# A change to a kernel

A Trainium2 kernel in raw Bass. Each change is traced through the code before it is run; then its result is given, and at the end why.

## The inputs

From the reference program:

~~~python
D_MODEL = 1024
BATCH = 1
SEQ = 512
DEPTH = 2
CHUNK = 64
Q_BLOCK = 128
HEAD_DIM = 64
MIX_HEADS = D_MODEL // HEAD_DIM
A_HEADS = MIX_HEADS // 2
A_KV_HEADS = 2
A_GROUP = A_HEADS // A_KV_HEADS
A_WINDOW = 128
A_BACK = A_WINDOW // CHUNK - 1
B_HEADS = MIX_HEADS - A_HEADS
B_BACK = 8
REL_CLIP = 256
REL_TABLE = 2 * REL_CLIP + 1
C_HEADS = MIX_HEADS // 2
D_HEADS = MIX_HEADS - C_HEADS
INDEX_HEADS = 4
INDEX_DIM = 64
INDEX_TOPK = 256
FF_HIDDEN = ((8 * D_MODEL + 3 * 256 - 1) // (3 * 256)) * 256
N_EVEN = (DEPTH + 1) // 2
N_ODD = DEPTH // 2
ATTN_SCALE = HEAD_DIM ** -0.5
INDEX_SCALE = (INDEX_DIM * INDEX_HEADS) ** -0.5
RMS_EPS = 1e-6
AB_SIZES = (A_HEADS * HEAD_DIM, A_KV_HEADS * HEAD_DIM, A_KV_HEADS * HEAD_DIM,
            B_HEADS * HEAD_DIM, B_HEADS * HEAD_DIM, B_HEADS * HEAD_DIM)
AB_IN = sum(AB_SIZES)
CD_IN = sum(CD_SIZES)
AB_OUT = (A_HEADS + B_HEADS) * HEAD_DIM
CD_OUT = (C_HEADS + D_HEADS) * HEAD_DIM
_drawn_inputs = setup_inputs
def setup_inputs(seed: int = 0) -> dict:
    key = jax.random.key(seed)
    ks = jax.random.split(key, 23)
    nrm = lambda k, shape, s: jax.random.normal(k, shape, jnp.float32) * s
    gain = lambda k, shape: 1.0 + 0.05 * jax.random.normal(k, shape, jnp.float32)
    return {
        'x': nrm(ks[0], (BATCH, SEQ, D_MODEL), 1.0),
        'c': nrm(ks[1], (BATCH, D_MODEL), 1.0),
        'ada_w': nrm(ks[2], (DEPTH, D_MODEL, 6 * D_MODEL), 0.5 * D_MODEL ** -0.5),
        'ada_b': nrm(ks[3], (DEPTH, 6 * D_MODEL), 0.01),
        'mix_norm_g': gain(ks[4], (DEPTH, D_MODEL)),
        'ffn_norm_g': gain(ks[5], (DEPTH, D_MODEL)),
        'ab_w_in': nrm(ks[6], (N_EVEN, D_MODEL, AB_IN), D_MODEL ** -0.5),
        'ab_w_out': nrm(ks[7], (N_EVEN, AB_OUT, D_MODEL), AB_OUT ** -0.5),
        'a_q_norm': gain(ks[8], (N_EVEN, HEAD_DIM)),
        'a_k_norm': gain(ks[9], (N_EVEN, HEAD_DIM)),
        'a_sink': nrm(ks[10], (N_EVEN, A_HEADS), 1.0),
        'b_q_norm': gain(ks[11], (N_EVEN, HEAD_DIM)),
        'b_k_norm': gain(ks[12], (N_EVEN, HEAD_DIM)),
        'b_rel_bias': nrm(ks[13], (N_EVEN, B_HEADS, REL_TABLE), 0.5),
        'cd_w_in': nrm(ks[14], (N_ODD, D_MODEL, CD_IN), D_MODEL ** -0.5),
        'cd_w_out': nrm(ks[15], (N_ODD, CD_OUT, D_MODEL), CD_OUT ** -0.5),
        'c_q_norm': gain(ks[16], (N_ODD, HEAD_DIM)),
        'c_k_norm': gain(ks[17], (N_ODD, HEAD_DIM)),
        'c_forget_bias': 3.0 + nrm(ks[18], (N_ODD, C_HEADS), 0.5),
        'd_q_norm': gain(ks[19], (N_ODD, HEAD_DIM)),
        'd_k_norm': gain(ks[20], (N_ODD, HEAD_DIM)),
        'ffn_w_gate_up': nrm(ks[21], (DEPTH, D_MODEL, 2 * FF_HIDDEN), D_MODEL ** -0.5),
        'ffn_w_down': nrm(ks[22], (DEPTH, FF_HIDDEN, D_MODEL), FF_HIDDEN ** -0.5),
    }
def setup_inputs(seed=0):
    import zlib
    import numpy as np
    out = dict(_drawn_inputs(seed))
    spreads = {}
    factors = {'ada_b': 3.128,
     'mix_norm_g': 2.777,
     'a_q_norm': 8.0,
     'a_k_norm': 8.0,
     'a_sink': 3.679,
     'b_q_norm': 8.0,
     'b_k_norm': 8.0,
     'b_rel_bias': 3.861,
     'c_q_norm': 8.0,
     'c_k_norm': 8.0,
     'c_forget_bias': 3.013,
     'd_q_norm': 8.0,
     'd_k_norm': 8.0}
    for name, (base, spread) in spreads.items():
        noise = np.random.default_rng([zlib.crc32(name.encode()), seed]).standard_normal(out[name].shape)
        drawn = base * np.exp(spread * noise) if base else spread * noise
        out[name] = __import__('jax').numpy.asarray(drawn.astype(out[name].dtype))
    for name, factor in factors.items():
        out[name] = (out[name] * factor).astype(out[name].dtype)
    return out
~~~

## The kernel

This version passes the check below. Parts that the changes do not touch are left out, as marked.

~~~python
from contextlib import ExitStack
import numpy as np
import concourse.bass as bass
from concourse import mybir
F32 = mybir.dt.float32
F32R = mybir.dt.float32r
BF16 = mybir.dt.bfloat16
I32 = mybir.dt.int32
ALU = mybir.AluOpType
ACT = mybir.ActivationFunctionType
AX = mybir.AxisListType
P = 128
D = 1024
S = 512
KC = D // P
TT = S // P
HD = 64
CHUNK = 64
FF = 2816
FT = FF // P
HALF = (12, 10)
AB_IN, CD_IN = 2304, 2508
IN_W = (AB_IN, CD_IN)
IN_SLOTS = (9, 10)
SLOT_BASE = (0, IN_SLOTS[0] + 4 + FT + 16)
REL = 256
RELW = 640
BIG = 1e30
OUT_OF_REACH = -1e38
TAKEN = -3.4e38
TOPK = 128
EPS = 1e-6
QA, KA, VA, QB, KB, VB = 0, 512, 640, 768, 1280, 1792
QC, KCOL, VC, FC, QD, KD, VD, QI, KI, WI = 0, 512, 1024, 1536, 1544, 2056, 2120, 2184, 2440, 2504
NORMED = (((QA, 10, 0), (QB, 16, 10)), ((QC, 16, 0), (QD, 9, 16)))
NSTAT = 26
class Group:
    def __init__(self, kind, qcol, qstat, kcol, kstat, vcol, qgain, kgain):
        self.kind, self.qcol, self.qstat, self.kcol, self.kstat = kind, qcol, qstat, kcol, kstat
        self.vcol, self.qgain, self.kgain = vcol, qgain, kgain
        self.own_keys = kind in "BC"
GROUPS = ((Group("A", QA, 0, KA, 8, VA, 8, 9), Group("B", QB, 10, KB, 18, VB, 10, 11)),
          (Group("C", QC, 0, KCOL, 8, VC, 12, 13), Group("D", QD, 16, KD, 24, VD, 14, 15)))
PAIRS, HEADS, UNITS = 8, 16, 64
# ... lines 45 to 61 left out
    def __init__(self, what, buf, h, col, stat, gain, pair, step):
        self.what, self.buf, self.h = what, buf, h
        self.col, self.stat, self.gain = col, stat, gain
        self.pair, self.step = pair, step
        self.n = 0
# ... lines 67 to 82 left out
JOBS = (layer_jobs(0), layer_jobs(1))
for number, each in enumerate(JOBS[0] + JOBS[1]):
    each.n = number
BLOCKS = (tuple(range(9)), (8, 9, 6, 7, 0, 1, 2, 3, 4, 5))
INDEX_COLS = (KI, QI, QI + HD, QI + 2 * HD, QI + 3 * HD)
INDEX_TURNS = {(2, 1): 0, (2, 2): 1, (2, 3): 2, (3, 0): 3, (3, 1): 4}
INDEX_PRODUCTS = {(3, 2): (1, 0), (3, 3): (1, 2), (4, 0): (2, 0), (4, 1): (2, 2), (4, 2): (3, 0),
                  (4, 3): (3, 2)}
TOP_K_SLOTS = {4: (0, 5), 5: (5, 13), 6: (13, 21), 7: (21, 29), 8: (29, 34), 9: (34, 39)}
TOP_K_LATE = 39
STATS = ({(8, 0): (0, 1), (8, 1): (2,), (8, 2): (3,)},
         {(8, 0): (0,), (8, 2): (1,), (9, 0): (2,), (9, 2): (3,)})
FORGET_SLOT, CUM_AT = 4, (5, 3)
SPREAD = {(6, 0): 0, (6, 1): 1, (6, 2): 2, (6, 3): 3, (7, 0): 4, (7, 1): 5, (7, 2): 6, (7, 3): 7}
SCALE_LAG, TURN_LAG, OUT_LAG, VALUES_LAG, O_HI_LAG, O_LO_LAG = 1, 3, 3, 8, 9, 10
LAY_AHEAD = 3
STEPS = UNITS + O_LO_LAG
DIAGS = 4
RING, SCORE_W = 5, 514
ROUNDS = TOPK // 8
W_FREE, RAW_FREE, ADA_FREE, ACC_FREE, PEV_FREE = 2, 2, 8, 2, 4
GA_FREE, GHI_FREE, GLO_FREE = 2, 2, 2
def build_program(nc, x, c, ada_w, ada_b, mix_norm_g, ffn_norm_g, ab_w_in, ab_w_out, a_q_norm,
# ... lines 106 to 109 left out
    with ctx:
        arena = nc.alloc_sbuf_tensor("arena", [P, 52000], F32)
        del arena
        base = [16640]
        def at(name, shape, dt=F32, offset=None):
            size = int(np.prod(shape[1:])) * (2 if dt == BF16 else 4)
            if offset is None:
                offset = base[0]
                base[0] += (size + 63) // 64 * 64
            t = nc.alloc_sbuf_tensor_at(name, shape, dt, offset=offset)
            return t, offset
        def sb(name, shape, dt=F32, offset=None):
            return at(name, shape, dt, offset)[0]
# ... lines 123 to 142 left out
        PT = [sb(f"PT{i}", [P, TT, S], offset=hlo_at + 8192 * i) for i in range(2)]
        U = base[0]
# ... lines 145 to 154 left out
        TRI = sb("TRI", [P, 896], offset=U + TT * CD_IN * 4)
        SEL = sb("SEL", [8, 8, P], offset=U + TT * CD_IN * 4 + 3584)
# ... lines 157 to 163 left out
        DS_OFF = (0, 128, 384, 768)
# ... lines 165 to 170 left out
        AD = sb("AD", [P, S])
        AW = sb("AW", [P, 256])
# ... lines 173 to 210 left out
        psum = [ctx.enter_context(nc.psum_tensor(f"bank{i}", [P, 512], F32)) for i in range(8)]
        rel_scratch = nc.dram_tensor("rel_scratch", (8, RELW), F32, kind="Internal").ap()
        def sem(name):
            return ctx.enter_context(nc.semaphore(name))
# ... lines 215 to 296 left out
        OUT_BASE = [SLOT_BASE[l] + IN_SLOTS[l] for l in range(2)]
        GU_BASE = [[OUT_BASE[l] + 4, OUT_BASE[l] + 4 + HALF[0] + 8] for l in range(2)]
        DN_BASE = [[GU_BASE[l][0] + HALF[0], GU_BASE[l][1] + HALF[1]] for l in range(2)]
        N_SMALL = 6 + 1 + 16 + 2
        IN_BASE = (0, IN_SLOTS[0])
        ALL_EV = [4 * (IN_BASE[l] + IN_SLOTS[l]) + PEV_FREE for l in range(2)]
        IX_EV = 4 * (IN_BASE[1] + 2) + PEV_FREE
        def in_width(l, j):
            return min(256, IN_W[l] - 256 * j)
        def in_slot_width(l, i):
            return KC * in_width(l, BLOCKS[l][i]) if i < IN_SLOTS[l] else 2048
        def out_parts(l, pair):
            g, p = GROUPS[l][pair // 4], pair % 4
            hi = projR[l][:, :, g.qcol + P * p:g.qcol + P * p + P]
            if g.own_keys:
                return hi, projR[l][:, :, g.kcol + P * p:g.kcol + P * p + P]
            lo = (loA if g.kind == "A" else loD)[:, p, :]
            return hi, lo.rearrange("p (t c) -> p t c", t=TT)
        def out_bank(pair):
            return psum[4 if pair % 2 == 0 else 7]
        X_BASE = (0, 8, 24, 32)
# ... lines 318 to 320 left out
            def first_panel(p):
                src = ada_w[0].rearrange("(k p) c -> p k c", p=P)
                for half in range(2):
                    sp.dma_start(ada_first[p][half][:, :, :],
                                 src[:, 4 * half:4 * half + 4, 512 * p:512 * p + 512])\
                        .then_inc(first_in[p], 16)
# ... lines 327 to 348 left out
            def load(n, parity, dst_src):
                sp.wait_ge(w_lo, n + 1)
                for dst, src in dst_src:
                    sp.dma_start(dst, src).then_inc(raw_in[parity], 16)
            def in_slot(l, col, width, parity):
                dst = raw[parity][:, 0:KC * width].rearrange("p (k c) -> p k c", k=KC)
                src = w_in[l].rearrange("(k p) c -> p k c", p=P)
                return [(dst[:, 4 * a:4 * a + 4, :], src[:, 4 * a:4 * a + 4, bass.ds(col, width)])
                        for a in range(2)]
            def out_slot(l, i, parity):
                dst = raw[parity][:, :].rearrange("p (k c) -> p k c", k=KC)
                src = w_out[l].rearrange("(k p) c -> p k c", p=P)
                return [(dst[:, 4 * a:4 * a + 4, :],
                         src[:, 4 * a:4 * a + 4, 256 * i:256 * i + 256]) for a in range(2)]
            def gu_slot(l, col, parity):
                dst = raw[parity][:, :].rearrange("p (h k c) -> p h k c", h=2, k=KC)
                src = ffn_w_gate_up[l].rearrange("(k p) c -> p k c", p=P)
                return [(dst[:, h], src[:, :, bass.ds(col + FF * h, P)]) for h in range(2)]
            def down_slot(l, half, col, parity):
                n_k = HALF[half]
                row = P * HALF[0] * half
                dst = raw[parity][:, 0:n_k * P].rearrange("p (k c) -> p k c", k=n_k)
                src = ffn_w_down[l, row:row + P * n_k, :].rearrange("(k p) c -> p k c", p=P)
                m = n_k // 2
                return [(dst[:, a * m:a * m + m, :], src[:, a * m:a * m + m, bass.ds(col, P)])
                        for a in range(2)]
# ... lines 375 to 420 left out
            def step(ins):
                n_const[0] += 1
                ins.then_inc(consts, 1)
                pool.wait_ge(consts, n_const[0])
            def ada_load(l, a, col, half):
                pool.wait_ge(ac_step, a * 4 + 4)
                src = ada_w[l].rearrange("(k p) c -> p k c", p=P)
                pool.dma_start(ada[half][:, :, :],
                               src[:, 4 * half:4 * half + 4, bass.ds(col, 512)])\
                    .then_inc(ada_in[half], 16)
# ... lines 431 to 444 left out
            def add_squares(nn):
                for m in range(1, KC - 1):
                    pool.wait_ge(q_sq, 8 * nn + m + 1)
                    if m >= 2:
                        pool.wait_ge(sq_add, 6 * nn + m - 1)
                    nc.gpsimd.tensor_tensor(tmp[0][:, :], tmp[0][:, :], sq[m % 2][:, :],
                                            ALU.add).then_inc(sq_add, 1)
# ... lines 452 to 455 left out
            def lay_out(l, job):
                if job.n >= 2:
                    pool.wait_ge(j_mm, job.n - 1)
                for half in range(2):
                    dst = jn[job.n % 2][:, :, HD * half:HD * half + HD]
                    src = proj[l][:, :, job.col:job.col + HD]
                    ins = nc.gpsimd.tensor_tensor(
                        dst, src, rs[:, :, job.stat:job.stat + 1].to_broadcast([P, TT, HD]),
                        ALU.mult)
                ins.then_inc(j_in, 1)
# ... lines 466 to 514 left out
        def _(act):
# ... lines 516 to 518 left out
            act.sem_inc(g_hi, GHI_FREE)
            def cut_hi(n, b, landed, width):
                act.wait_ge(raw_in[b], landed)
                act.wait_ge(w_used, n + 1)
                nc.scalar.activation(whi[b][:, 0:width], raw[b][:, 0:width], ACT.Copy)\
                    .then_inc(w_hi, 1)
            def landed(n):
                return 32 * (n // 2 + 1)
            def square(nn, m):
                act.wait_ge(x_done, X_BASE[nn] + m + 1)
                if m >= 3:
                    act.wait_ge(sq_add, 6 * nn + m - 2)
                elif nn > 0:
                    act.wait_ge(ss_mm, 2 * nn)
                nc.scalar.activation((tmp[0] if m == 0 else sq[m % 2])[:, :], xT[:, m, :],
                                     ACT.Square).then_inc(q_sq, 1)
            def norm_h(nn, shift, l):
                act.wait_ge(ss_mm, 2 * nn + 2)
                nc.scalar.activation(nsr[:, :], psum[6][:, 0:TT], ACT.Sqrt, bias=epsc[:, 0:1],
                                     scale=1.0 / D).then_inc(n_rt, 1)
                for k in range(KC):
                    act.wait_ge(h_t, 8 * nn + k + 1)
                    nc.scalar.activation(hhi[:, k, :], tmp[k % 2][:, :], ACT.Identity,
                                         bias=mods[:, l, shift + k:shift + k + 1])\
                        .then_inc(h_hi, 1)
            def in_out(l, s, t, width, col):
                if t < 3:
                    act.wait_ge(p_mm, s * 3 + (t + 1))
                else:
                    act.wait_ge(w_used, s + (SLOT_BASE[l] - IN_BASE[l] + 1 + W_FREE))
                nc.scalar.activation(proj[l][:, t, bass.ds(col, width)],
                                     psum[t][:, 0:width], ACT.Copy).then_inc(p_ev, 1)
# ... lines 551 to 553 left out
            for m in range(KC):
                square(0, m)
            cut_hi(0, 0, landed(0), 2048)
            for l in range(2):
                n0, s0 = SLOT_BASE[l], IN_BASE[l]
                norm_h(2 * l, 0, l)
                nst = NORMED[l][1][2] + NORMED[l][1][1]
                if l == 0:
                    with act.Fori(0, 4) as pair_of_slots:
                        i = pair_of_slots * 2
                        for j in range(2):
                            b = (n0 + j + 1) % 2
                            cut_hi(i + (n0 + j + 1), b, i * 16 + landed(n0 + j + 1),
                                   2048)
                            for t in range(TT):
                                in_out(l, i + (s0 + j), t, 256, i * 256 + 256 * j)
                for i in range(8 if l == 0 else 0, IN_SLOTS[l]):
                    cut_hi(n0 + i + 1, (n0 + i + 1) % 2, landed(n0 + i + 1),
                           in_slot_width(l, i + 1))
                    if l == 1 and i == FORGET_SLOT:
                        act.wait_ge(fg_z, 2)
                        nc.scalar.activation(ze[:, :, :], za[:, :, :], ACT.Exp, scale=-1.0)\
                            .then_inc(fg_e, 1)
                        act.wait_ge(fg_e, 1)
                        nc.scalar.activation(za[:, :, :], ze[:, :, :], ACT.Ln,
                                             bias=ones[:, 0:1]).then_inc(fg_l, 1)
                    for t in range(TT):
                        if i == IN_SLOTS[l] - 1 and t == TT - 1:
                            act.wait_ge(st_rd, 4 * l + TT)
                            nc.scalar.activation(rt[:, :, 0:nst], ssq[:, :, 0:nst], ACT.Sqrt,
# ... lines 584 to 599 left out
                                .then_inc(cm_ev, 1)
                        if l == 1 and (i, t) in SPREAD:
                            h = SPREAD[i, t]
                            act.wait_ge(cm_mm, 2 + h)
                            nc.scalar.activation(nck[:, h, :], psum[4 + 3 * (h % 2)][:, :],
                                                 ACT.Copy).then_inc(cm_ev, 1)
                        if l == 1 and (i, t) in INDEX_TURNS:
                            n = INDEX_TURNS[i, t]
                            act.wait_ge(ij_mm, n + 1)
                            dst = ikh if n == 0 else iq[n - 1]
                            nc.scalar.activation(dst[:, :], psum[5 + n % 2][:, :], ACT.Copy)\
                                .then_inc(ij_hi, 1)
                        if l == 1 and (i, t) in INDEX_PRODUCTS:
# ... lines 613 to 615 left out
                                act.wait_ge(ix_mm, u + 1)
                                if u >= 2:
                                    act.wait_ge(ix_ac, u - 1)
                                nc.scalar.activation(sq[h % 2][:, 0:P * (tile + 1)],
                                                     psum[4 + 3 * (h % 2)][:, 0:P * (tile + 1)],
                                                     ACT.Relu).then_inc(ix_rl, 1)
                def part_hi(job):
                    act.wait_ge(j_mm, job.n + 1)
                    if job.pair >= 2:
                        act.wait_ge(sc_mm, UNITS * l + 8 * (job.pair - 1))
                    dst = (qs if job.what == "q" else kh)[job.buf][job.h]
                    gain = (qg8 if job.what == "q" else cols2)[:, job.gain:job.gain + 1]
                    nc.scalar.activation(dst[:, :], psum[5 + job.n % 2][:, :], ACT.Copy,
                                         scale=gain).then_inc(j_hi, 1)
                if l == 0:
                    act.wait_ge(bt_ok, 1)
                def exps(v):
                    u = Unit(l, v)
                    w = u.width + (u.group.kind == "A")
                    act.wait_ge(sc_mx, u.n + 1)
                    nc.scalar.activation(Ssb[:, v % RING, 0:w], Ssb[:, v % RING, 0:w], ACT.Exp,
                                         bias=nm[:, v % RING:v % RING + 1],
                                         accum_out=rsum[:, v % RING:v % RING + 1]).then_inc(sc_ex, 1)
                def probs_out(v):
                    u = Unit(l, v)
                    act.wait_ge(pt_mm, u.n + 1)
                    if u.head >= 2:
                        act.wait_ge(pv_mm, HEADS * l + u.head - 1)
                    nc.scalar.activation(
                        PT[u.h][:, u.first:u.t + 1, P * u.t:P * u.t + P],
                        psum[2 + v % 2][:, 0:u.width].rearrange("p (k c) -> p k c", c=P),
                        ACT.Copy).then_inc(pt_ev, 1)
                def output_hi(pair):
                    act.wait_ge(pv_mm, HEADS * l + 2 * pair + 2)
                    nc.scalar.activation(
                        out_parts(l, pair)[0],
                        out_bank(pair)[:, :].rearrange("p (t c) -> p t c", t=TT),
                        ACT.Copy).then_inc(o_hi, 1)
# ... lines 654 to 666 left out
                for i in range(4):
                    n = OUT_BASE[l] + i
                    cut_hi(n + 1, (n + 1) % 2, landed(n + 1), 2048)
                    for m in (2 * i, 2 * i + 1):
                        square(2 * l + 1, m)
                norm_h(2 * l + 1, 24, l)
                for half in range(2):
                    nh, n0, f0 = HALF[half], GU_BASE[l][half], FT * l + HALF[0] * half
                    def hidden(n, f, b, out_ap):
                        act.wait_ge(w_used, n + (1 + W_FREE))
                        act.wait_ge(g_a, f + 1)
                        nc.scalar.activation(sq[b][:, :], psum[2 * b][:, :], ACT.Silu)\
                            .then_inc(g_si, 1)
                        act.wait_ge(g_a, f + (1 + GA_FREE))
                        nc.scalar.activation(out_ap, tmp[b][:, :], ACT.Copy).then_inc(g_hi, 1)
                    with act.Fori(0, nh // 2 - 1) as pair_of_slots:
                        i = pair_of_slots * 2
                        for j in range(2):
                            b = (n0 + j + 1) % 2
                            cut_hi(i + (n0 + j + 1), b, i * 16 + landed(n0 + j + 1), 2048)
                            hidden(i + (n0 + j), i + (f0 + j), j,
                                   acthi[:, bass.ds(i + j, 1), :])
                    for j in (nh - 2, nh - 1):
                        nxt = 2048 if j < nh - 1 else nh * P
                        cut_hi(n0 + j + 1, (n0 + j + 1) % 2, landed(n0 + j + 1), nxt)
                        hidden(n0 + j, f0 + j, j % 2, acthi[:, j:j + 1, :])
                    n0 = DN_BASE[l][half]
                    squares = l == 0 and half == 1
                    if not squares:
                        with act.Fori(0, 3) as pair_of_slots:
                            i = pair_of_slots * 2
                            for j in range(2):
                                b = (n0 + j + 1) % 2
                                cut_hi(i + (n0 + j + 1), b, i * 16 + landed(n0 + j + 1), nh * P)
                    for j in range(0 if squares else 6, 8):
                        if not (l == 1 and half == 1 and j == 7):
                            cut_hi(n0 + j + 1, (n0 + j + 1) % 2, landed(n0 + j + 1),
                                   nh * P if j < 7 else 2048)
                        if squares:
                            square(2, j)
# ... lines 707 to 712 left out
        def _(dve):
# ... lines 714 to 718 left out
            def link(ins):
                links[0] += 1
                ins.then_inc(dchain, 1)
                dve.wait_ge(dchain, links[0])
            def cut_lo(n, b, width):
                dve.wait_ge(w_hi, n + 1)
                nc.vector.tensor_tensor(wlo[b][:, 0:width], raw[b][:, 0:width],
                                        whi[b][:, 0:width], ALU.subtract).then_inc(w_lo, 1)
            def ada_panel(panel, landed, b, first=False, late=False):
                for half in range(2):
                    if first:
                        dve.wait_ge(first_in[panel], 32)
                    else:
                        dve.wait_ge(ada_in[half], landed)
                    for k in range(4):
                        s = 4 * half + k
                        halves = ada_first[panel] if first else ada
                        src, by = halves[half][:, k, :], cond[:, s:s + 1]
                        dve.wait_ge(ac_step, panel * 8 + (s + ADA_FREE))
                        if s == 0:
                            dve.wait_ge(acc_used, panel + (1 if first or not late else 2))
                            ins = nc.vector.tensor_scalar(acc[b][:, :], src, by, None, ALU.mult)
                        else:
                            ins = nc.vector.scalar_tensor_tensor(
                                out=acc[b][:, :], in0=src, scalar=by, in1=acc[b][:, :],
                                op0=ALU.mult, op1=ALU.add)
                        ins.then_inc(ac_step, 1)
            def take_mods(l, lo, hi, panels):
                dve.wait_ge(acc_used, panels + ACC_FREE)
                link(nc.vector.tensor_tensor(mods[:, l, lo:hi], psum[7][:, lo:hi],
                                             cols1[:, 48 * l + lo:48 * l + hi], ALU.add))
            def take_coef(nn, l, scale, gain):
                link(nc.vector.scalar_tensor_tensor(
                    out=coef[:, nn, :], in0=mods[:, l, scale:scale + 8], scalar=1.0,
                    in1=cols1[:, gain:gain + 8], op0=ALU.add, op1=ALU.mult))
            def inverse(out_ap, root, mean, t1):
                link(nc.vector.reciprocal(out_ap, root))
                link(nc.vector.tensor_tensor(t1, out_ap, out_ap, ALU.mult))
                link(nc.vector.tensor_tensor(t1, t1, mean, ALU.mult))
                link(nc.vector.tensor_scalar(t1, t1, -0.5, 1.5, ALU.mult, ALU.add))
                return nc.vector.tensor_tensor(out_ap, out_ap, t1, ALU.mult)
            def norm_h(nn, l, shift):
                dve.wait_ge(n_rt, nn + 1)
                link(nc.vector.tensor_scalar(nms[:, :], psum[6][:, 0:TT], 1.0 / D, EPS,
                                             ALU.mult, ALU.add))
                link(inverse(nrs[:, :], nsr[:, :], nms[:, :], nnt[:, :]))
                for t in range(TT):
                    ins = nc.vector.tensor_scalar(diag[:, t, :], ident[:, :], nrs[:, t:t + 1],
                                                  None, ALU.mult)
                ins.then_inc(n_dg, 1)
                dve.wait_ge(n_bc, nn + 1)
                def lo(k):
                    dve.wait_ge(h_hi, 8 * nn + k + 1)
                    nc.vector.scalar_tensor_tensor(
                        out=hlo[:, k, :], in0=tmp[k % 2][:, :],
                        scalar=mods[:, l, shift + k:shift + k + 1], in1=hhi[:, k, :],
                        op0=ALU.add, op1=ALU.subtract).then_inc(h_lo, 1)
                for k in range(KC):
# ... lines 777 to 800 left out
            def top_k(r):
                t, q = 1 + r // ROUNDS, r % ROUNDS
                w = P * (t + 1)
                row = dsel[:, DS_OFF[t]:DS_OFF[t] + w]
                if q == 0:
                    link(nc.vector.memset(
                        dsel[0:CHUNK, DS_OFF[t] + w - 64:DS_OFF[t] + w], OUT_OF_REACH))
                nc.vector.max(top8[:, :], row).then_inc(tk, 1)
                dve.wait_ge(tk, 2 * r + 1)
                nc.vector.match_replace(row, top8[:, :], row, TAKEN).then_inc(tk, 1)
                dve.wait_ge(tk, 2 * r + 2)
                if q == ROUNDS - 1:
                    link(nc.vector.tensor_scalar(row, row, 2 * OUT_OF_REACH, BIG,
                                                 ALU.is_gt, ALU.mult))
                    link(nc.vector.tensor_tensor(row, row, AD[:, S - w:S], ALU.add))
# ... lines 816 to 839 left out
            take_coef(0, 0, 8, 96)
            cut_lo(0, 0, 2048)
            for l in range(2):
                n0, s0 = SLOT_BASE[l], IN_BASE[l]
                nst = NORMED[l][1][2] + NORMED[l][1][1]
                norm_h(2 * l, l, 0)
                if l == 0:
                    with dve.Fori(0, 4) as pair_of_slots:
                        i = pair_of_slots * 2
                        for j in range(2):
                            cut_lo(i + (n0 + j + 1), (n0 + j + 1) % 2, 2048)
                            ada_panel(i + (4 + j), i * 16 + 16 * (1 + j), j)
                for i in range(8 if l == 0 else 0, IN_SLOTS[l]):
                    cut_lo(n0 + i + 1, (n0 + i + 1) % 2, in_slot_width(l, i + 1))
                    if l == 1 and i == FORGET_SLOT:
                        dve.wait_ge(p_ev, 4 * (s0 + 3) + PEV_FREE)
                        link(nc.vector.tensor_tensor(
                            zt[:, :, :], proj[1][:, :, FC:FC + 8],
                            fb[:, :].unsqueeze(1).to_broadcast([P, TT, 8]), ALU.add))
                        nc.vector.scalar_tensor_tensor(
# ... lines 860 to 898 left out
                        if (i, t) in INDEX_PRODUCTS:
                            index_scores(*INDEX_PRODUCTS[i, t])
                    for q in range(*TOP_K_SLOTS.get(i, (0, 0))):
                        if q == 0:
                            dve.wait_ge(ix_ac, 12)
                        top_k(q)
                if l == 0:
                    take_mods(0, 16, 48, 12)
                    take_coef(1, 0, 32, 112)
                    nc.vector.memset(scr4[:, 0:1], 0.0).then_inc(mods_done, 1)
                def part_lo(job):
                    dve.wait_ge(j_hi, job.n + 1)
                    rows = slice(HD, P) if job.what == "q" else slice(0, P)
                    hi = (qs if job.what == "q" else kh)[job.buf][job.h][rows, :]
                    lo = (qs if job.what == "q" else kl)[job.buf][job.h][rows, :]
                    src = psum[5 + job.n % 2][rows, :]
                    gain = (qg8 if job.what == "q" else cols2)[rows, job.gain:job.gain + 1]
                    nc.vector.scalar_tensor_tensor(out=lo, in0=src, scalar=gain, in1=hi,
                                                   op0=ALU.mult, op1=ALU.subtract)\
                        .then_inc(j_lo, 1)
# ... lines 919 to 925 left out
                def add_bias(v):
# ... lines 927 to 950 left out
                    nc.vector.tensor_reduce(nm[:, v % RING:v % RING + 1], Ssb[:, v % RING, 0:w],
                                            AX.X, ALU.max, negate=True).then_inc(sc_mx, 1)
                def invert_sum(v):
                    dve.wait_ge(sc_ex, UNITS * l + v + 1)
                    nc.vector.reciprocal(rinv[:, v % RING:v % RING + 1],
                                         rsum[:, v % RING:v % RING + 1]).then_inc(sc_rc, 1)
                def output_lo(pair):
                    dve.wait_ge(o_hi, PAIRS * l + pair + 1)
                    hi, lo = out_parts(l, pair)
                    nc.vector.tensor_tensor(
                        lo, out_bank(pair)[:, :].rearrange("p (t c) -> p t c", t=TT), hi,
                        ALU.subtract).then_inc(o_lo, 1)
# ... lines 963 to 977 left out
                def add_chunk(bank, gate, m, x_ap):
                    nc.vector.scalar_tensor_tensor(
                        out=x_ap, in0=psum[bank][:, :], scalar=mods[:, l, bass.ds(gate + m, 1)]
                        if not isinstance(m, int) else mods[:, l, gate + m:gate + m + 1],
                        in1=x_ap, op0=ALU.mult, op1=ALU.add).then_inc(x_done, 1)
                for i in range(4):
                    n = OUT_BASE[l] + i
                    cut_lo(n + 1, (n + 1) % 2, 2048)
                    dve.wait_ge(y_half, 4 * l + i + 1)
                    add_chunk(4, 16, 2 * i, xT[:, 2 * i, :])
# ... lines 988 to 990 left out
                for half in range(2):
                    nh, n0, f0 = HALF[half], GU_BASE[l][half], FT * l + HALF[0] * half
                    def hidden(n, f, b, hi_ap, lo_ap):
                        dve.wait_ge(g_si, f + 1)
                        dve.wait_ge(g_hi, f + 1)
                        dve.wait_ge(g_lo, f + 1)
                        nc.vector.tensor_tensor(tmp[b][:, :], sq[b][:, :], psum[2 * b + 1][:, :],
                                                ALU.mult).then_inc(g_a, 1)
                        dve.wait_ge(g_hi, f + (1 + GHI_FREE))
                        nc.vector.tensor_tensor(lo_ap, tmp[b][:, :], hi_ap, ALU.subtract)\
                            .then_inc(g_lo, 1)
                    with dve.Fori(0, nh // 2 - 1) as pair_of_slots:
                        i = pair_of_slots * 2
                        for j in range(2):
                            cut_lo(i + (n0 + j + 1), (n0 + j + 1) % 2, 2048)
                            if l == 0 and j == 0:
                                ada_panel(pair_of_slots + (12 + 6 * half),
                                          pair_of_slots * 16 + 16 * (9 + 6 * half), 0, late=True)
                            hidden(i + (n0 + j), i + (f0 + j), j,
                                   acthi[:, bass.ds(i + j, 1), :], actlo[:, bass.ds(i + j, 1), :])
                    for j in (nh - 2, nh - 1):
                        cut_lo(n0 + j + 1, (n0 + j + 1) % 2, 2048 if j < nh - 1 else nh * P)
                        if l == 0 and j == nh - 2:
                            ada_panel(17 + 5 * half, 16 * (14 + 5 * half), 0, late=True)
                        if l == 0 and half == 1 and j == nh - 1:
                            ada_panel(23, 16 * 20, 0, late=True)
                        hidden(n0 + j, f0 + j, j % 2, acthi[:, j:j + 1, :], actlo[:, j:j + 1, :])
                    if l == 0 and half == 1:
                        take_mods(1, 0, 48, 24)
                        take_coef(2, 1, 8, 104)
                        take_coef(3, 1, 32, 120)
                    n0 = DN_BASE[l][half]
                    with dve.Fori(0, 3) as pair_of_slots:
                        i = pair_of_slots * 2
                        for j in range(2):
                            cut_lo(i + (n0 + j + 1), (n0 + j + 1) % 2, nh * P)
                            dve.wait_ge(w_used, i + (n0 + j + 1 + W_FREE))
                            add_chunk(4 + j, 40, i + j, xT[:, bass.ds(i + j, 1), :])
                    for j in (6, 7):
                        if not (l == 1 and half == 1 and j == 7):
                            cut_lo(n0 + j + 1, (n0 + j + 1) % 2, nh * P if j == 6 else 2048)
                        dve.wait_ge(w_used, n0 + j + 1 + W_FREE)
                        add_chunk(4 + j % 2, 40, j, xT[:, j, :])
        @block.tensor
        def _(pe):
            pe.sem_inc(w_used, W_FREE)
            pe.sem_inc(acc_used, ACC_FREE)
            def three(dst, a_hi, a_lo, b_hi, b_lo, first, last):
                nc.tensor.matmul(dst, a_hi, b_hi, start=first, stop=False)
                nc.tensor.matmul(dst, a_hi, b_lo, start=False, stop=False)
                return nc.tensor.matmul(dst, a_lo, b_hi, start=False, stop=last)
            def sum_squares(nn):
                for last, src in enumerate((tmp[0], sq[1])):
                    if last:
                        pe.wait_ge(q_sq, 8 * nn + 8)
                    else:
                        pe.wait_ge(sq_add, 6 * nn + 6)
                    for t in range(TT):
                        ins = nc.tensor.matmul(psum[6][:, t:t + 1], src[:, P * t:P * t + P],
                                               ones[:, 0:1], start=not last and t == 0,
                                               stop=last == 1, skip_group_check=True)
                    ins.then_inc(ss_mm, 1)
            def spread(nn):
                pe.wait_ge(n_dg, nn + 1)
                for t in range(TT):
                    ins = nc.tensor.matmul(psum[5][:, P * t:P * t + P], ones[:, :], diag[:, t, :],
                                           start=True, stop=True)
                ins.then_inc(n_bc, 1)
            def mods_mm(panel, b, col):
                pe.wait_ge(ac_step, panel * 8 + (8 + ADA_FREE))
                for j in range(4):
                    ins = nc.tensor.matmul(psum[7][:, bass.ds(col + j, 1)],
                                           acc[b][:, P * j:P * j + P], ones[:, 0:1],
                                           start=True, stop=True)
                ins.then_inc(acc_used, 1)
# ... lines 1066 to 1084 left out
            for l in range(2):
# ... lines 1086 to 1122 left out
                def accumulate():
                    pe.wait_ge(consts, N_CONST1)
                    pe.wait_ge(fg_n, 1)
                    pe.wait_ge(ix_rl, 12)
                    for t in range(TT):
                        ins = nc.tensor.matmul(psum[4][0:8, :], zt[:, t, :],
                                               TRI[:, 384 - P * t:896 - P * t],
                                               start=t == 0, stop=t == TT - 1)
                    ins.then_inc(cm_mm, 1)
                def spread_head(h):
                    pe.wait_ge(cm_ev, max(h, 1))
                    nc.tensor.matmul(psum[4 + 3 * (h % 2)][:, :], SEL[:, h, :], cumT[:, :],
                                     start=True, stop=True).then_inc(cm_mm, 1)
                def turn_index(m):
                    pe.wait_ge(ij_in, m + 1)
                    if m >= 2:
                        pe.wait_ge(ij_lo, m - 1)
                    for t in range(TT):
                        ins = nc.tensor.transpose(psum[5 + m % 2][:, P * t:P * t + P],
                                                  ijn[m % 2][:, t, :], ident[:, :])
                    ins.then_inc(ij_mm, 1)
                def index_products(t, head):
                    pe.wait_ge(ij_lo, 5)
                    for h in (head, head + 1):
                        u = 4 * (t - 1) + h
                        if u >= 2:
                            pe.wait_ge(ix_rl, u - 1)
                        dst = psum[4 + 3 * (h % 2)][:, 0:P * (t + 1)]
                        query = iq[h][:, P * t:P * t + P]
                        nc.tensor.matmul(dst, query, ikh[:, 0:P * (t + 1)],
                                         start=True, stop=False)
                        nc.tensor.matmul(dst, query, ikl[:, 0:P * (t + 1)],
                                         start=False, stop=True).then_inc(ix_mm, 1)
                project_first(n0, s0, 256)
                if l == 0:
# ... lines 1158 to 1167 left out
                def turn(job):
                    pe.wait_ge(j_in, job.n + 1)
                    if job.n >= 2:
                        pe.wait_ge(j_lo, job.n - 1)
                    for t in range(TT):
                        ins = nc.tensor.transpose(psum[5 + job.n % 2][:, P * t:P * t + P],
                                                  jn[job.n % 2][:, t, :], ident[:, :])
                    ins.then_inc(j_mm, 1)
# ... lines 1176 to 1204 left out
                def turn_probs(v):
                    u = Unit(l, v)
                    pe.wait_ge(sc_dg, u.n + 1)
                    if u.n >= 2:
                        pe.wait_ge(pt_ev, u.n - 1)
                    for k in range(u.t + 1 - u.first):
                        ins = nc.tensor.matmul(psum[2 + v % 2][:, P * k:P * k + P],
                                               Ssb[:, v % RING, P * k:P * k + P],
                                               dg[v % DIAGS][:, :], start=True, stop=True)
                    ins.then_inc(pt_mm, 1)
# ... lines 1215 to 1235 left out
                for v in range(STEPS):
# ... lines 1237 to 1243 left out
                    if 0 <= v - TURN_LAG < UNITS:
                        turn_probs(v - TURN_LAG)
                def chunk(bank, b, nk, cols, parts, late=None):
                    for k in range(nk):
                        if late is not None and k == nk - 1:
                            pe.wait_ge(*late)
                        a = cols(k)
                        hi, lo = parts(k)
                        ins = three(psum[bank][:, :], whi[b][:, a:a + P], wlo[b][:, a:a + P],
                                    hi, lo, k == 0, k == nk - 1)
                    return ins
# ... lines 1255 to 1267 left out
                for half in range(2):
                    nh, n0, f0 = HALF[half], GU_BASE[l][half], FT * l + HALF[0] * half
                    def gate_up(n, f, b, j):
                        pe.wait_ge(w_lo, n + (1 + RAW_FREE))
                        pe.wait_ge(g_a, f + 1)
                        for q in range(2):
                            ins = chunk(2 * j + q, b, KC, lambda k: 1024 * q + P * k,
                                        lambda k: (hhi[:, k, :], hlo[:, k, :]))
                        ins.then_inc(w_used, 1)
                    def gate_up_first(n, f):
                        b = n % 2
                        pe.wait_ge(w_lo, n + (1 + RAW_FREE))
                        pe.wait_ge(g_a, f + 1)
                        for k in range(KC):
                            pe.wait_ge(h_lo, 16 * l + 8 + k + 1)
                            for q in range(2):
                                a = 1024 * q + P * k
                                ins = three(psum[q][:, :], whi[b][:, a:a + P], wlo[b][:, a:a + P],
                                            hhi[:, k, :], hlo[:, k, :], k == 0, k == KC - 1)
                        ins.then_inc(w_used, 1)
                    if half == 0:
                        gate_up_first(n0, f0)
                        with pe.Fori(0, nh // 2 - 1) as pair_of_slots:
                            i = pair_of_slots * 2
                            for j in (1, 2):
                                gate_up(i + (n0 + j), i + (f0 + j), (n0 + j) % 2, j % 2)
                            if l == 0:
                                mods_mm(pair_of_slots + 12, 0, pair_of_slots * 4)
                        gate_up(n0 + nh - 1, f0 + nh - 1, (n0 + nh - 1) % 2, (nh - 1) % 2)
                        if l == 0:
                            mods_mm(17, 0, 4 * 5)
                    else:
                        with pe.Fori(0, nh // 2) as pair_of_slots:
                            i = pair_of_slots * 2
                            for j in range(2):
                                gate_up(i + (n0 + j), i + (f0 + j), (n0 + j) % 2, j)
                            if l == 0:
                                mods_mm(pair_of_slots + 18, 0, pair_of_slots * 4 + 4 * 6)
                        if l == 0:
                            mods_mm(23, 0, 4 * 11)
                    tiles_done = FT * l + HALF[0] * half + nh + GLO_FREE
                    pe.wait_ge(g_lo, tiles_done - 1)
                    n0 = DN_BASE[l][half]
                    def down(n, y, b, j):
                        pe.wait_ge(w_lo, n + (1 + RAW_FREE))
                        pe.wait_ge(x_done, y + 7)
                        chunk(4 + j, b, nh, lambda k: P * k,
                              lambda k: (acthi[:, k, :], actlo[:, k, :]),
                              (g_lo, tiles_done)).then_inc(w_used, 1)
                    y0 = 24 * l + 8 + 8 * half
                    with pe.Fori(0, 4) as pair_of_slots:
                        i = pair_of_slots * 2
                        for j in range(2):
                            down(i + (n0 + j), i + (y0 + j), (n0 + j) % 2, j)
                    if l == 0 and half == 1:
                        sum_squares(2)
            for m in range(KC):
                pe.wait_ge(x_done, 48 + m + 1 if m else 8 + 48)
                if m >= 2:
                    pe.wait_ge(yt_ev, m - 1)
                for t in range(TT):
                    ins = nc.tensor.transpose(psum[m % 2][:, P * t:P * t + P],
                                              xT[:, m, P * t:P * t + P], ident[:, :])
                ins.then_inc(yt_mm, 1)
_INS = ['x', 'c', 'ada_w', 'ada_b', 'mix_norm_g', 'ffn_norm_g', 'ab_w_in', 'ab_w_out', 'a_q_norm',
# ... lines 1333 to 1335 left out
_OUTS = [((1, 512, 1024), 'float32')]
def kernel(**inputs):
# ... lines 1338 to 1343 left out
    for name in _INS:
        a = _np.ascontiguousarray(inputs[name])
        arrays[f"in_{name}_dram"] = a
        args.append(nc.dram_tensor(f"in_{name}_dram", a.shape, _mybir.dt.from_np(a.dtype),
                                   kind="ExternalInput").ap())
    for i, (shape, dtype) in enumerate(_OUTS):
        dt = _mybir.dt.from_np(_np.dtype(dtype))
        args.append(nc.dram_tensor(f"out_{i}_dram", shape, dt, kind="ExternalOutput").ap())
# ... lines 1352 to 1355 left out
~~~

## The check

Each version is built for the chip and then run in the instruction-level simulator with its race detector on. The run must end, and the outputs must be finite and agree with the reference within bounds. A version can fail by a data race, a semaphore race, a deadlock, NaN or inf, wrong values, a read of memory that it has not written, or a refusal by the build. The simulator fills memory that was never written with NaN and refuses most reads of bytes that still belong to an earlier tile.

## Change 1, to the kernel above

~~~diff
--- before.py
+++ after.py
@@ -536,6 +536,8 @@
                 act.wait_ge(ss_mm, 2 * nn + 2)
                 nc.scalar.activation(nsr[:, :], psum[6][:, 0:TT], ACT.Sqrt, bias=epsc[:, 0:1],
                                      scale=1.0 / D).then_inc(n_rt, 1)
+                n = (SLOT_BASE[l] if shift == 0 else GU_BASE[l][0]) + 1
+                cut_hi(n, n % 2, landed(n), in_slot_width(l, 1) if shift == 0 else 2048)
                 for k in range(KC):
                     act.wait_ge(h_t, 8 * nn + k + 1)
                     nc.scalar.activation(hhi[:, k, :], tmp[k % 2][:, :], ACT.Identity,
@@ -562,14 +564,11 @@
                     with act.Fori(0, 4) as pair_of_slots:
                         i = pair_of_slots * 2
                         for j in range(2):
-                            b = (n0 + j + 1) % 2
-                            cut_hi(i + (n0 + j + 1), b, i * 16 + landed(n0 + j + 1),
-                                   2048)
                             for t in range(TT):
                                 in_out(l, i + (s0 + j), t, 256, i * 256 + 256 * j)
+                            cut_hi(i + (n0 + j + 2), (n0 + j) % 2, i * 16 + landed(n0 + j + 2),
+                                   2048)
                 for i in range(8 if l == 0 else 0, IN_SLOTS[l]):
-                    cut_hi(n0 + i + 1, (n0 + i + 1) % 2, landed(n0 + i + 1),
-                           in_slot_width(l, i + 1))
                     if l == 1 and i == FORGET_SLOT:
                         act.wait_ge(fg_z, 2)
                         nc.scalar.activation(ze[:, :, :], za[:, :, :], ACT.Exp, scale=-1.0)\
@@ -619,6 +618,9 @@
                                 nc.scalar.activation(sq[h % 2][:, 0:P * (tile + 1)],
                                                      psum[4 + 3 * (h % 2)][:, 0:P * (tile + 1)],
                                                      ACT.Relu).then_inc(ix_rl, 1)
+                    if i + 2 <= IN_SLOTS[l]:
+                        cut_hi(n0 + i + 2, (n0 + i) % 2, landed(n0 + i + 2),
+                               in_slot_width(l, i + 2))
                 def part_hi(job):
                     act.wait_ge(j_mm, job.n + 1)
                     if job.pair >= 2:
@@ -679,17 +681,19 @@
                             .then_inc(g_si, 1)
                         act.wait_ge(g_a, f + (1 + GA_FREE))
                         nc.scalar.activation(out_ap, tmp[b][:, :], ACT.Copy).then_inc(g_hi, 1)
+                    if half == 1:
+                        cut_hi(n0 + 1, (n0 + 1) % 2, landed(n0 + 1), 2048)
                     with act.Fori(0, nh // 2 - 1) as pair_of_slots:
                         i = pair_of_slots * 2
                         for j in range(2):
-                            b = (n0 + j + 1) % 2
-                            cut_hi(i + (n0 + j + 1), b, i * 16 + landed(n0 + j + 1), 2048)
                             hidden(i + (n0 + j), i + (f0 + j), j,
                                    acthi[:, bass.ds(i + j, 1), :])
+                            cut_hi(i + (n0 + j + 2), (n0 + j) % 2, i * 16 + landed(n0 + j + 2),
+                                   2048)
                     for j in (nh - 2, nh - 1):
-                        nxt = 2048 if j < nh - 1 else nh * P
-                        cut_hi(n0 + j + 1, (n0 + j + 1) % 2, landed(n0 + j + 1), nxt)
                         hidden(n0 + j, f0 + j, j % 2, acthi[:, j:j + 1, :])
+                        if j == nh - 2:
+                            cut_hi(n0 + nh, (n0 + nh) % 2, landed(n0 + nh), nh * P)
                     n0 = DN_BASE[l][half]
                     squares = l == 0 and half == 1
                     if not squares:
@@ -766,6 +770,8 @@
                     ins = nc.vector.tensor_scalar(diag[:, t, :], ident[:, :], nrs[:, t:t + 1],
                                                   None, ALU.mult)
                 ins.then_inc(n_dg, 1)
+                n = (SLOT_BASE[l] if shift == 0 else GU_BASE[l][0]) + 1
+                cut_lo(n, n % 2, in_slot_width(l, 1) if shift == 0 else 2048)
                 dve.wait_ge(n_bc, nn + 1)
                 def lo(k):
                     dve.wait_ge(h_hi, 8 * nn + k + 1)
@@ -847,10 +853,9 @@
                     with dve.Fori(0, 4) as pair_of_slots:
                         i = pair_of_slots * 2
                         for j in range(2):
-                            cut_lo(i + (n0 + j + 1), (n0 + j + 1) % 2, 2048)
                             ada_panel(i + (4 + j), i * 16 + 16 * (1 + j), j)
+                            cut_lo(i + (n0 + j + 2), (n0 + j) % 2, 2048)
                 for i in range(8 if l == 0 else 0, IN_SLOTS[l]):
-                    cut_lo(n0 + i + 1, (n0 + i + 1) % 2, in_slot_width(l, i + 1))
                     if l == 1 and i == FORGET_SLOT:
                         dve.wait_ge(p_ev, 4 * (s0 + 3) + PEV_FREE)
                         link(nc.vector.tensor_tensor(
@@ -902,6 +907,8 @@
                         if q == 0:
                             dve.wait_ge(ix_ac, 12)
                         top_k(q)
+                    if i + 2 <= IN_SLOTS[l]:
+                        cut_lo(n0 + i + 2, (n0 + i) % 2, in_slot_width(l, i + 2))
                 if l == 0:
                     take_mods(0, 16, 48, 12)
                     take_coef(1, 0, 32, 112)
@@ -999,22 +1006,23 @@
                         dve.wait_ge(g_hi, f + (1 + GHI_FREE))
                         nc.vector.tensor_tensor(lo_ap, tmp[b][:, :], hi_ap, ALU.subtract)\
                             .then_inc(g_lo, 1)
+                    if half == 1:
+                        cut_lo(n0 + 1, (n0 + 1) % 2, 2048)
                     with dve.Fori(0, nh // 2 - 1) as pair_of_slots:
                         i = pair_of_slots * 2
                         for j in range(2):
-                            cut_lo(i + (n0 + j + 1), (n0 + j + 1) % 2, 2048)
                             if l == 0 and j == 0:
-                                ada_panel(pair_of_slots + (12 + 6 * half),
-                                          pair_of_slots * 16 + 16 * (9 + 6 * half), 0, late=True)
+                                ada_panel(pair_of_slots + (12 + 7 * half),
+                                          pair_of_slots * 16 + 16 * (9 + 7 * half), 0, late=True)
                             hidden(i + (n0 + j), i + (f0 + j), j,
                                    acthi[:, bass.ds(i + j, 1), :], actlo[:, bass.ds(i + j, 1), :])
+                            cut_lo(i + (n0 + j + 2), (n0 + j) % 2, 2048)
                     for j in (nh - 2, nh - 1):
-                        cut_lo(n0 + j + 1, (n0 + j + 1) % 2, 2048 if j < nh - 1 else nh * P)
                         if l == 0 and j == nh - 2:
-                            ada_panel(17 + 5 * half, 16 * (14 + 5 * half), 0, late=True)
-                        if l == 0 and half == 1 and j == nh - 1:
-                            ada_panel(23, 16 * 20, 0, late=True)
+                            ada_panel(17 + 6 * half, 16 * (14 + 6 * half), 0, late=True)
                         hidden(n0 + j, f0 + j, j % 2, acthi[:, j:j + 1, :], actlo[:, j:j + 1, :])
+                        if j == nh - 2:
+                            cut_lo(n0 + nh, (n0 + nh) % 2, nh * P)
                     if l == 0 and half == 1:
                         take_mods(1, 0, 48, 24)
                         take_coef(2, 1, 8, 104)
@@ -1031,6 +1039,8 @@
                             cut_lo(n0 + j + 1, (n0 + j + 1) % 2, nh * P if j == 6 else 2048)
                         dve.wait_ge(w_used, n0 + j + 1 + W_FREE)
                         add_chunk(4 + j % 2, 40, j, xT[:, j, :])
+                        if l == 0 and half == 0 and j == 6:
+                            ada_panel(18, 16 * 15, 0, late=True)
         @block.tensor
         def _(pe):
             pe.sem_inc(w_used, W_FREE)
@@ -1302,9 +1312,7 @@
                             for j in range(2):
                                 gate_up(i + (n0 + j), i + (f0 + j), (n0 + j) % 2, j)
                             if l == 0:
-                                mods_mm(pair_of_slots + 18, 0, pair_of_slots * 4 + 4 * 6)
-                        if l == 0:
-                            mods_mm(23, 0, 4 * 11)
+                                mods_mm(pair_of_slots + 19, 0, pair_of_slots * 4 + 4 * 7)
                     tiles_done = FT * l + HALF[0] * half + nh + GLO_FREE
                     pe.wait_ge(g_lo, tiles_done - 1)
                     n0 = DN_BASE[l][half]
@@ -1319,8 +1327,11 @@
                         i = pair_of_slots * 2
                         for j in range(2):
                             down(i + (n0 + j), i + (y0 + j), (n0 + j) % 2, j)
-                    if l == 0 and half == 1:
-                        sum_squares(2)
+                    if l == 0:
+                        if half == 0:
+                            mods_mm(18, 0, 4 * 6)
+                        else:
+                            sum_squares(2)
             for m in range(KC):
                 pe.wait_ge(x_done, 48 + m + 1 if m else 8 + 48)
                 if m >= 2:
~~~

### Trace

1. Hunks in order.
 - Act `norm_h`: adds `cut_hi` of slot `SLOT_BASE[l]+1` or `GU_BASE[l][0]+1` after the `Sqrt` (`raw`, `whi`, `raw_in`, `w_used`, `w_hi`).
 - Act layer 0 input loop: `cut_hi` goes from before `in_out` with offset +1 to after it with offset +2.
 - Act unrolled input slots: same, guarded by `i + 2 <= IN_SLOTS[l]`.
 - Act gate/up: a first cut for half 1, then cuts after `hidden`.
 - DVE `norm_h`: adds `cut_lo` between `n_dg` and `n_bc` (`wlo`, `w_lo`).
 - DVE input loop and unrolled slots: as on Act.
 - DVE gate/up: as on Act; half 1 panels become 19 to 23.
 - DVE down: panel 18 after `j == 6` of half 0 (`acc[0]`, `ada_in`, `ac_step`).
 - PE half 1: `mods_mm(pair_of_slots + 19, ...)`, and the lone `mods_mm(23)` goes.
 - PE down: `mods_mm(18, 0, 24)` after the half 0 loop (bank 7, `acc_used`).

2. Is every slot cut once and in order? Bases: `SLOT_BASE=(0,51)`, `OUT_BASE=(9,61)`, `GU_BASE=((13,33),(65,85))`, `DN_BASE=((25,43),(77,95))`.
 Layer 0: cut 0 up front, cut 1 in `norm_h`. Loop pair 0 gives 2 and 3, pair 1 gives 4 and 5, pair 3 gives 8 and 9. At `i=8`, 10 <= 9 is false. Output slots cut 10 to 13, and the second `norm_h` cuts 14. Half 0: `n0=13`, five trips give 15 to 24, `j=10` gives 25. Down gives 26 to 33. Half 1: 34, four trips give 35 to 42, `j=8` gives 43. Down gives 44 to 51.
 Layer 1: 52 in `norm_h`, `i=0..8` gives 53 to 61, then 62 to 65 and 66; half 0 gives 67 to 76 and 77; down gives 78 to 85; half 1 gives 86, then 87 to 94 and 95; down ends at 102. DVE has the same numbers, so `w_hi` and `w_lo` stay consecutive.

3. Do widths and parities match the loads? Slot 52 has width 8*min(256, 2508-2304) = 1632, which `in_slot_width(1, 1)` gives. Slot 9 is cut in the loop with 2048, and slot 61 uses index `IN_SLOTS[l]`, hence 2048. Slot 25 gets 1536 and 43 gets 1280, equal to `nh * P`. Parity `(n0 + j) % 2` equals `(n0 + j + 2) % 2`. In the loop the landed value for slot 17 (i=2, j=0, n0=13) is 32 + landed(15) = 32 + 256 = 288, and landed(17) = 32*9 = 288. These agree.

4. Where do the cuts sit relative to the old order? The old body for slot i+1 began with the cut of i+2; the new body for slot i ends with it. The two positions are adjacent, across loop trips too. DVE keeps its order of cut 1, panel 4, cut 2, panel 5. Only the first cut of each normed phase moves in time, ahead of the h loop.

5. Can the hoisted `cut_hi` overwrite weights in use? It waits `act.wait_ge(w_used, n + 1)`, with `W_FREE` 2. For n=14 that is 15, so 13 slots used, 0 to 12; slot 12, the last user of parity 0, is finished. For n=52 the wait is 53, so slots 0 to 50 are used. For n=1 the preload meets the wait. `cut_lo` waits `w_hi`, set only after that wait, so `wlo` is protected too.

6. Can the hoisted cuts deadlock? Act sends `n_rt` before `cut_hi`; DVE waits `n_rt`, sends `n_dg`, then waits `w_hi`. Act's cut needs `raw_in`. The load of slot 14 needs `w_lo >= 15`, with `RAW_FREE` 2 meaning 13 cuts done, slots 0 to 12. Those precede it. PE's `spread` needs only `n_dg`, already sent. Nothing in the chain waits on `h_hi` or `h_lo`. Part of the SP program is left out; the printed `load` has only the `w_lo` wait.

7. Could the earlier write hit a live buffer? In the first norm, Act's cut of slot 1 now waits for `ss_mm` but no longer for `h_t`, so it may run beside DVE's reads of `ada_first`. The placement of `ada_first`, `whi`, `wlo` and `diag` is in omitted lines. `cut_hi(0, 0, ...)` already writes `whi[0]` with no wait on the panels, so that buffer is apart from `ada_first`; for `whi[1]` the printed lines do not decide. DVE's `cut_lo` of slot 1 comes while PE may read `diag`; overlap of `diag` with `wlo` is likewise unseen. No printed line shows an overlap, so neither is counted as a fault.

8. Same-engine neighbours: the `Sqrt` writes `nsr`, the cut reads `raw` and writes `whi`. On DVE, `diag` comes after a linked `inverse`, and the cut reads `raw` and `whi`, the latter behind `w_hi`. The following `lo(k)` reads `tmp`, `mods`, `hhi`. No unsynchronised read-after-write arises. All operands are SBUF and used by these instructions already. The names `SLOT_BASE`, `GU_BASE`, `landed`, `in_slot_width` are defined in reach.

9. Are panels consecutive? Half 0 runs 12 to 16 in the loop, then 17 at `j=10`. Panel 18 runs in down. Half 1 runs 19+p for p=0..3, then 17+6 = 23 at `j=8`. Landed values are 16*(panel-3): 18 gives 240 = 16*15, 19 gives 256 = 16*(9+7), 23 gives 320 = 16*20. The `ac_step` waits follow the same numbering.

10. Does `acc[0]` stay safe? With `late=True` panel 18 waits `acc_used >= 20`, less `ACC_FREE` that is 18 products, 0 to 17. `mods_mm(17)` is issued before down. Panel 19 waits for 21, so product 18 is complete. Panel 22 waits for 24, so product 21 is. PE waits `panel * 8 + 16` before reading, 160 for panel 18, which is 19 full panels plus the 8 free.

11. Does panel 18 close a cycle? PE runs down slots 25 to 32, then `mods_mm(18)`. Slot 32 needs `w_lo`, whose cut at `j=6` stands before panel 18 on DVE. DVE's `j=7` chunk needs slot 32 used, which PE does before `mods_mm(18)`. The ada load waits only on `ac_step`, by `pool.wait_ge(ac_step, a * 4 + 4)`; Pool's surrounding order is left out. No cycle.

12. Half 1 cycle test: at p=2 DVE panel 21 needs product 20, issued by PE after gate_up tiles 2 and 3. DVE has run `hidden` of tile 3 by then, so PE has passed them and product 20 needs only panel 20. At the end, panel 23 needs product 22, after tiles 6 and 7. PE's fifth trip does tiles 8 and 9; tile 9's cut (slot 42) is issued after `hidden` of tile 7, before panel 23. Product 23 follows. No cycle. Half 0 is the same: panel 17 needs product 16, after gate_up tile 10, whose cut came after `hidden` of tile 8.

13. Columns and bank 7: panels 12 to 17 fill columns 0 to 20 by fours, 18 fills 24, 19+p fills 28+4p, and 23 fills 44. All 48 are written before `take_mods(1, 0, 48, 24)`, which waits 26. Down uses banks 4 and 5, gate/up uses 0 to 3, so bank 7 has no other user there. The Trainium skill's PSUM page says `first_mm` clears bits and not data, and nothing accumulates across these columns, so earlier columns survive.

14. Weighing: slot order, widths, landed counts, panel numbering and columns all close. The riskiest new access is the early `whi` write in `norm_h`, closed against its readers by `act.wait_ge(w_used, n + 1)`; what remains is overlap in unseen placement lines. The forecast is that the version should pass.

Verdict before the run: it passes the check (chance of passing: 87 in 100).

### Result

The version passed the check.

## Why change 1 passed

A near version deadlocked:

~~~text
DeadlockException: Deadlock detected!
simulate(): machine quiescent with 27 timeline(s) still parked — deadlock:
  core 0 I-1062: parked on SemWait { wait: SyncWait { sync_type: semaphore, id: 170, ant_name: Some("ij_mm"), wait_mode: sem_ge_imm, wait_value: Some(3), wait_reg: None }, receive_overhead_ns: 35 }
  core 0 I-10681: parked on SemWait { wait: SyncWait { sync_type: semaphore, id: 121, ant_name: Some("w_lo"), wait_mode: sem_ge_reg, wait_value: None, wait_reg: Some("SP_tmp_417") }, receive_overhead_ns: 0 }
[cut]
~~~

From that version to this one:

~~~diff
--- before.py
+++ after.py
@@ -603,7 +603,4 @@
                             nc.scalar.activation(nck[:, h, :], psum[4 + 3 * (h % 2)][:, :],
                                                  ACT.Copy).then_inc(cm_ev, 1)
-                    if i + 2 <= IN_SLOTS[l]:
-                        cut_hi(n0 + i + 2, (n0 + i) % 2, landed(n0 + i + 2),
-                               in_slot_width(l, i + 2))
                         if l == 1 and (i, t) in INDEX_TURNS:
                             n = INDEX_TURNS[i, t]
@@ -622,4 +619,7 @@
                                                      psum[4 + 3 * (h % 2)][:, 0:P * (tile + 1)],
                                                      ACT.Relu).then_inc(ix_rl, 1)
+                    if i + 2 <= IN_SLOTS[l]:
+                        cut_hi(n0 + i + 2, (n0 + i) % 2, landed(n0 + i + 2),
+                               in_slot_width(l, i + 2))
                 def part_hi(job):
                     act.wait_ge(j_mm, job.n + 1)
~~~

The weakest place is the unrolled input loop on the Activation queue. There the added `if i + 2 <= IN_SLOTS[l]:` must stand after the whole `for t in range(TT):` body. This version puts it after the `INDEX_PRODUCTS` block, so each `(i, t)` test still runs for every t. The cut of slot i+2 then directly precedes the next trip's first work, where the old cut stood.

In the near version the same `if`, at the outer indentation, comes before `if l == 1 and (i, t) in INDEX_TURNS:`. That closes the t loop and pulls the test into the new `if`, where t is always 3. Keys `(2, 1)` and `(2, 2)` are never met. The first turn met is `(2, 3)`, n = 2, which waits for `ij_mm` 3, the value in the message's first park.

PE runs turns 0 and 1, then `turn_index(2)` stops at `pe.wait_ge(ij_lo, m - 1)`, value 1. Activation never sent `ij_hi` for turn 0, so likely the Vector side, whose index lines are left out, never sent `ij_lo`. The park on `w_lo` is likely downstream. The deciding rule comes from the code: Python nesting fixes which waits and increments each queue receives.

The trace in hindsight. The forecast was right. Step 4 decided it: "The two positions are adjacent" is what keeps the queue order. It did not set the new `if` against the nested `INDEX_TURNS` and `INDEX_PRODUCTS` tests, the place where the near version broke, and step 14 named another risk.



Recounted: slots reach 102, slot 52 is 1632 wide, landed for slot 17 is 288, and panels 18, 19 and 23 wait for 240, 256 and 320.

Steps 6, 7 and 11 touched left-out lines and said so: the SP program, buffer placement and Pool's order. The pass settles, for the simulator, that step 7's possible overlaps give no fault and that no cycle forms. The chip is not run.

To carry over. When a block is moved to the end of an unrolled slot loop in Python, check which loop and `if` own the lines after it, and count per (i, t) that each queue still emits every increment its partners wait for.
